# A change to a kernel

A Trainium2 kernel in raw Bass. Each change is traced through the code before it is run; then its result is given, and at the end why.

## The inputs

From the reference program:

~~~python
D_MODEL = 1024
BATCH = 1
SEQ = 256
DEPTH = 1
DEC_BATCH = 8
DEC_SEQ = 8
PAST_LEN = 2048
PAGE_SIZE = 128
N_META = 16
RET_HEADS = 4
RET_DK = D_MODEL // RET_HEADS
RET_DV = 2 * RET_DK
RET_CHUNK = 128
CONV_CH = D_MODEL
CONV_WIDTH = 31
N_EXPERTS = 16
N_GROUPS = 4
EXPERTS_PER_GROUP = N_EXPERTS // N_GROUPS
TOP_K = 2
D_EXPERT = D_MODEL
ROPE_BASE = 10000.0
LN_EPS = 1e-5
N_Q = RET_HEADS * RET_DK
N_K = RET_HEADS * RET_DK
N_V = RET_HEADS * RET_DV
N_G = RET_HEADS * RET_DV
N_GLU = 2 * CONV_CH
N_MERGE = 2 * D_MODEL
N_IN = N_Q + N_K + N_V + N_G + N_GLU + N_MERGE
SPLITS = (N_Q, N_Q + N_K, N_Q + N_K + N_V, N_Q + N_K + N_V + N_G,
          N_Q + N_K + N_V + N_G + CONV_CH, N_Q + N_K + N_V + N_G + N_GLU,
          N_Q + N_K + N_V + N_G + N_GLU + D_MODEL)
kernel_name = "retention_conformer_conv_grouped_moe_deepnorm_step"
_drawn_inputs = setup_inputs
def setup_inputs(seed: int = 0) -> dict:
    key = jax.random.key(seed)
    ks = jax.random.split(key, 24)
    f32 = jnp.float32
    beta = (8.0 * DEPTH) ** -0.25
    nrm = lambda k_, shp: jax.random.normal(k_, shp, dtype=f32)
    col_scale = jnp.ones((N_IN,), f32).at[N_Q + N_K:N_Q + N_K + N_V].set(beta)
    return {
        "x_prompt": nrm(ks[0], (BATCH, SEQ, D_MODEL)),
        "x_sample": nrm(ks[1], (DEC_BATCH, DEC_SEQ, D_MODEL)),
        "state_ret": 0.1 * nrm(ks[2], (DEPTH, DEC_BATCH, RET_HEADS, RET_DK, RET_DV)),
        "state_conv": 0.5 * nrm(ks[3], (DEPTH, DEC_BATCH, CONV_WIDTH - 1, CONV_CH)),
        "meta_tokens": nrm(ks[4], (N_META, D_MODEL)),
        "w_in": nrm(ks[5], (DEPTH, D_MODEL, N_IN)) * (D_MODEL ** -0.5) * col_scale,
        "b_in": 0.02 * nrm(ks[6], (DEPTH, N_IN)),
        "w_ret_o": nrm(ks[7], (DEPTH, N_V, D_MODEL)) * (N_V ** -0.5) * beta,
        "conv_w": nrm(ks[8], (DEPTH, CONV_WIDTH, CONV_CH)) * (CONV_WIDTH ** -0.5),
        "conv_b": 0.02 * nrm(ks[9], (DEPTH, CONV_CH)),
        "conv_ln_g": 1.0 + 0.02 * nrm(ks[10], (DEPTH, CONV_CH)),
        "conv_ln_b": 0.02 * nrm(ks[11], (DEPTH, CONV_CH)),
        "w_conv_o": nrm(ks[12], (DEPTH, CONV_CH, D_MODEL)) * (CONV_CH ** -0.5) * beta,
        "b_conv_o": 0.02 * nrm(ks[13], (DEPTH, D_MODEL)),
        "w_out": nrm(ks[14], (DEPTH, D_MODEL, D_MODEL)) * (D_MODEL ** -0.5) * beta,
        "ln1_g": 1.0 + 0.02 * nrm(ks[15], (DEPTH, D_MODEL)),
        "ln1_b": 0.02 * nrm(ks[16], (DEPTH, D_MODEL)),
        "ln2_g": 1.0 + 0.02 * nrm(ks[17], (DEPTH, D_MODEL)),
        "ln2_b": 0.02 * nrm(ks[18], (DEPTH, D_MODEL)),
        "w_router": nrm(ks[19], (D_MODEL, N_EXPERTS)) * (D_MODEL ** -0.5),
        "b_router": 0.01 * nrm(ks[20], (N_EXPERTS,)),
        "w_gate": nrm(ks[21], (DEPTH, N_EXPERTS, D_MODEL, D_EXPERT)) * (D_MODEL ** -0.5),
        "w_up": nrm(ks[22], (DEPTH, N_EXPERTS, D_MODEL, D_EXPERT)) * (D_MODEL ** -0.5),
        "w_down": nrm(ks[23], (DEPTH, N_EXPERTS, D_EXPERT, D_MODEL)) * (D_EXPERT ** -0.5) * beta,
    }
def setup_inputs(seed=0):
    import zlib
    import numpy as np
    out = dict(_drawn_inputs(seed))
    spreads = {}
    factors = {'conv_ln_g': 4.014,
     'conv_ln_b': 8.0,
     'b_conv_o': 3.886,
     'ln2_g': 8.191,
     'ln2_b': 8.308,
     'b_router': 2.851}
    for name, (base, spread) in spreads.items():
        noise = np.random.default_rng([zlib.crc32(name.encode()), seed]).standard_normal(out[name].shape)
        drawn = base * np.exp(spread * noise) if base else spread * noise
        out[name] = __import__('jax').numpy.asarray(drawn.astype(out[name].dtype))
    for name, factor in factors.items():
        out[name] = (out[name] * factor).astype(out[name].dtype)
    return out
~~~

## The kernel

This version passes the check below. Parts that the changes do not touch are left out, as marked.

~~~python
import numpy as np
import concourse.bass as bass
from concourse import mybir
from contextlib import ExitStack
D = 1024
KT = D // 128
H = 4
DK, DV = 256, 512
NB, NI = 8, 8
NS = NB * NI
NM, SEQ = 16, 256
NP = NM + SEQ
T = NS + NP
TT = 112
NT = T // TT
CW = 31
EL = NB * (CW - 1 + NI)
EXT = EL + CW - 1 + NP
NE, NG, EG = 16, 4, 4
CAP = 96
PAST = 2048
EPS = 1e-5
ALPHA = 2.0 ** 0.25
OFF = dict(q=0, k=D, v=2 * D, g=4 * D, ua=6 * D, ub=7 * D, mr=8 * D, mc=9 * D)
ATT_W = [T - i * TT for i in range(NT)]
ATT_AT = [0, ATT_W[0], ATT_W[0] + ATT_W[1]]
HQ, HKP, HKS, HGAM, HS = 0, NS, NS + NT, NS + NT + NB, NS + NT + NB + 1
TB = {}
# ... lines 29 to 34 left out
TBW = _at
VUB, VUA, VG, VCB, VCW = 0, 2, 4, 8, 10
NV = VCW + 2 * CW
VQK = NV
NVQ = NV + 4
# ... lines 40 to 53 left out
    def put(name, a):
        tab[:a.shape[0], TB[name][0]:TB[name][1]] = a
# ... lines 56 to 76 left out
    def __init__(self, before, names, times=1):
# ... lines 78 to 95 left out
    def uses_after(self):
        return [u + p * self.times for u, p in zip(self.uses0, self.per)]
    def done(self, name, it=0):
        return it * self.n + (self.base + self.at[name] + 1)
    def start(self, it=0):
        return it * self.n + self.base
    def used(self, name, it=0):
        b = self.bank[name]
        return it * self.per[b] + (self.uses0[b] + self.local[name])
    def emptied(self, name, it=0):
        b = self.bank[name]
        return it * self.per[b] + self.uses0[b]
def at_least(eng, sem, value):
    if not isinstance(value, int) or value > 0:
        eng.wait_ge(sem, value)
def alone(eng, waits_met):
    eng.sem_inc(waits_met, 1)
class Units:
    def __init__(self, before, n, times, last, tail):
        self.base = before.base + before.n * before.times if before else 0
        self.n, self.times, self.last, self.tail = n, times, last, tail
    def idx(self, u, it=0):
        return it * self.n + (self.base + u)
def program(nc, x_prompt, x_sample, state_ret, state_conv, meta_tokens, w_in, b_in, w_ret_o, conv_w, conv_b,
# ... lines 120 to 124 left out
    ALU, ACT, AX = mybir.AluOpType, mybir.ActivationFunctionType, mybir.AxisListType
# ... lines 126 to 128 left out
    with ctx:
        base = [(nc.sbuf_base + 31) // 32 * 32]
        high = [0]
        def sb(name, shape, dt=f32):
            size = 4 * int(np.prod(shape[1:]))
            t = nc.alloc_sbuf_tensor_at(name, shape, dt, offset=base[0])
            base[0] += (size + 31) // 32 * 32
            high[0] = max(high[0], base[0])
            return t
        def sem(name):
            return ctx.enter_context(nc.semaphore(name))
# ... lines 140 to 156 left out
        E = sb("E", [128, 2, EXT])
# ... lines 158 to 176 left out
        after = base[0]
# ... lines 178 to 183 left out
        u_tok = sb("u_tok", [NS, 256])
        up_tok = sb("up_tok", [CW - 1, 256])
        stats = sb("stats", [TT, NT, 6])
        mv = sb("mv", [TT, NT, 2])
# ... lines 188 to 208 left out
        MR, MH = 8, 3
        DR = 4
# ... lines 211 to 256 left out
        bank = [ctx.enter_context(nc.psum_tensor(f"bank{i}", [128, 512], f32)) for i in range(8)]
        ident = tab[:, TB["ident"][0]:TB["ident"][1]]
        PRE = Stage(None, [f"Pxt{i}" for i in range(6)] + ["Pvec", "Pbqk", "Pvec2"])
        HEAD = Stage(PRE, ["Fub0", "Fub1", "Fua0", "Fua1", "Phist0", "Phist1", "Fq0", "Fq1", "Fk0", "Fk1",
# ... lines 261 to 264 left out
        GATE = Stage(HEAD, ["Fmc0", "Fmc1", "Fmr0", "Fmr1"])
        MEAN = Stage(GATE, ["Pmean"])
        GATE1 = Stage(MEAN, ["Fmc0", "Fmc1", "Fmr0", "Fmr1"])
        VAR = Stage(GATE1, ["Pvar"])
        GATE2 = Stage(VAR, ["Fmc0", "Fmc1", "Fmr0", "Fmr1"], 2)
        CONV = Stage(GATE2, ["Fc0", "Fc1", "Fc2", "Fc3"], 2)
        WOUT = Stage(CONV, [x for n in range(2) for x in [f"-wp{n}{t}" for t in range(NT)] + [f"Pw{n}{t}" for t in range(NT)]])
        X1T = Stage(WOUT, [x for t in range(NT) for x in (f"Pxt{2 * t}", f"Pxt{2 * t + 1}", f"Plog{t}")] + ["Ppos"])
        MNAMES = [x for j in range(4) for x in (f"Fg{2 * j}", f"Fg{2 * j + 1}", f"Fu{2 * j}", f"Fu{2 * j + 1}")]
        MNAMES += [x for n in range(2) for x in [f"-dp{n}{t}" for t in range(NT)] + [f"Pd{n}{t}" for t in range(NT)]]
        MOE = Stage(X1T, MNAMES, NE)
        def expert_groups(p, following):
            return ([f"-g{p}0a", f"Fg{p}0", f"-u{p}0a", f"Fu{p}0", f"-g{p}1a", f"Fg{p}1", f"Pht{p}0"]
                    + [f"Pxt{p}{j}" for j in range(2)] * following + [f"-u{p}1a", f"Fu{p}1", f"-d{p}0a", f"Pht{p}1", f"-d{p}1a",
                       f"Pd{p}0", f"Pd{p}1"])
        FIRST = Stage(X1T, ["Pxt0", "Pxt1"])
        PAIR = Stage(FIRST, expert_groups(0, 1) + expert_groups(1, 1), NE // 2 - 1)
        LAST = Stage(PAIR, expert_groups(0, 1) + expert_groups(1, 0))
        U_HEAD = Units(None, 10, H, ["ub1", "ua1", "q1", "k1", "vp2", "v2", "g1", "g3", "wr3", "wr7"], [4])
        U_GATE = Units(U_HEAD, 2, 4, ["mc1", "mr1"], [2])
        U_CONV = Units(U_GATE, 2, 2, ["c1", "c3"], [2])
        U_WOUT = Units(U_CONV, 4, 1, ["wp02", "w02", "wp12", "w12"], [2])
        NORMS = 2 * H
        U_MOE = Units(None, 12, NE, [f"{x}{2 * j + 1}" for j in range(4) for x in "gu"] + ["dp02", "d02", "dp12", "d12"], [3, 3])
        def unit_groups(p):
            return [f"g{p}0a", f"g{p}0", f"u{p}0a", f"u{p}0", f"g{p}1a", f"g{p}1", f"u{p}1a", f"u{p}1",
                    f"d{p}0a", f"d{p}1a", f"d{p}0", f"d{p}1"]
        U_PAIR = Units(None, 24, NE // 2, unit_groups(0) + unit_groups(1), None)
        LEAD, MLEAD = 2, MR
# ... lines 294 to 337 left out
        def F_view(t, slot):
            return t[:, slot, :].rearrange("p (k n) -> p k n", k=KT)
        def T_view(t, slot):
            return t[:, slot, :].rearrange("p (k n) -> p k n", k=4)
        def samples(ap):
            return ap[:, 0:EL].rearrange("p (b w) -> p b w", b=NB)
        @block.sync
        def _(sp):
            sp.sem_inc(lo_ready, LEAD)
            sp.sem_inc(mlo_ready, MLEAD)
            for i in range(8):
                sp.sem_inc(evac[i], 1)
            sp.dma_start(tab[:], tables).then_inc(s_tab, 16)
            sp.dma_start(x_in[0:NS, 0, :], x_sample.rearrange("b i d -> (b i) d")).then_inc(s_x, 16)
            sp.dma_start(x_in[NS:NS + NM, 0, :], meta_tokens).then_inc(s_x, 16)
            sp.dma_start(x_in[NS + NM:TT, 0, :], x_prompt[0, 0:TT - NS - NM, :]).then_inc(s_x, 16)
            for t in range(1, NT):
                a = t * TT - NS - NM
                sp.dma_start(x_in[:, t, :], x_prompt[0, a:a + TT, :]).then_inc(s_x, 16)
            def unit(units, u, it, parts, view=F_view):
                c = units.idx(u, it)
                at_least(sp, lo_ready, c - 1 + LEAD)
                alone(sp, waits_met)
                slot = u % 2
                for a, b, src in parts:
                    sp.dma_start(view(raw, slot)[:, :, a:b], src).then_inc(raw_full[slot], 16)
            with sp.Fori(0, H) as h:
                for u, name in enumerate(("ub", "ua", "q", "k")):
                    unit(U_HEAD, u, h, [(0, 256, w_in_v[:, :, ds(h * 256 + OFF[name], 256)])])
                for j in range(2):
                    unit(U_HEAD, 4 + j, h, [(0, DV, w_in_v[:, 4 * j:4 * j + 4, ds(h * DV + OFF["v"], DV)])], T_view)
                for j in range(2):
                    unit(U_HEAD, 6 + j, h, [(0, 256, w_in_v[:, :, ds(h * DV + (OFF["g"] + 256 * j), 256)])])
                for j in range(2):
                    unit(U_HEAD, 8 + j, h, [(0, 512, w_ret_v[:, ds(h * 4, 4), 512 * j:512 * j + 512])], T_view)
            with sp.Fori(0, 4) as j:
                for u, name in enumerate(("mc", "mr")):
                    unit(U_GATE, u, j, [(0, 256, w_in_v[:, :, ds(j * 256 + OFF[name], 256)])])
            with sp.Fori(0, 2) as j:
                for u in range(2):
                    unit(U_CONV, u, j, [(0, 256, w_conv_v[:, :, ds(j * 512 + 256 * u, 256)])])
            for n in range(2):
                for half in range(2):
                    unit(U_WOUT, 2 * n + half, 0, [(0, 512, w_out_v[:, 4 * half:4 * half + 4, 512 * n:512 * n + 512])], T_view)
            def pair_unit(v, it):
                if v >= MR:
                    sp.wait_ge(mlo_ready, U_PAIR.idx(v, it) + (MLEAD + 1 - MR))
                    alone(sp, waits_met)
                more, v = divmod(v, 24)
                p, u = divmod(v, 12)
                w, n, half = ((w_gate, 0, u), (w_up, 0, u - 2), (w_gate, 1, u - 4), (w_up, 1, u - 6))[u // 2] if u < 8 else (w_down, u % 2, (u - 8) // 2)
                e = it * 2 + (2 * more + p)
                src = w[0][ds(e, 1)].rearrange("e (t p) n -> p (e t) n", p=128)
                sp.dma_start(T_view(mraw, v % MR), src[:, 4 * half:4 * half + 4, 512 * n:512 * n + 512]).then_inc(mraw_full[v % MR], 16)
            sp.wait_ge(mlo_done, 2)
            for v in range(MR):
# ... lines 394 to 398 left out
            sp.wait_ge(most_ready, 1)
            with sp.If(sp.value_load(most_i[0:1, 0:1], min_val=0, max_val=T) <= CAP):
                with sp.Fori(0, NE // 2 - 1) as it:
                    for v in range(MR, MR + 24):
                        pair_unit(v, it)
                for v in range(MR, 24):
                    pair_unit(v, NE // 2 - 1)
            with sp.Else():
                for i in range(MR):
                    sp.wait_ge(mraw_full[i], 16)
                with sp.Fori(0, NE) as e:
                    for u in range(12):
                        c = U_MOE.idx(u, e)
# ... lines 412 to 436 left out
        N_ROWS = 12
        @block.gpsimd
        def _(pool):
            def rows(dst, src):
                pool.dma_start(dst, src).then_inc(s_rows, 16)
# ... lines 442 to 444 left out
            rows(vrows[VUA:VUA + 2, :, :], hj(OFF["ua"], 2))
            rows(vrows[VG:VG + 4, :, :], hj(OFF["g"], 4))
            rows(vrows[VCB:VCB + 2, :, :], conv_b[0].rearrange("(h j p) -> j h p", h=H, j=2))
            for j in range(2):
                rows(vrows[VCW + j * CW:VCW + (j + 1) * CW, :, :],
                     conv_w[0].rearrange("w (h j p) -> j w h p", h=H, j=2)[j])
            rows(qkrows[:, :], b_in[0, 0:2 * D].rearrange("(a p) -> a p", p=256))
            for name, src in (("mc", b_v[OFF["mc"] // 128:OFF["mc"] // 128 + 8, :]),
                              ("mr", b_v[OFF["mr"] // 128:OFF["mr"] // 128 + 8, :]),
                              ("lng", conv_ln_g[0].rearrange("(a p) -> a p", p=128)),
                              ("lnb", conv_ln_b[0].rearrange("(a p) -> a p", p=128)),
                              ("bco", b_conv_o[0].rearrange("(a p) -> a p", p=128))):
                rows(v2rows[V2[name]:V2[name] + 8, :], src)
            pool.dma_start(wr_sb[:], w_router.rearrange("(t p) n -> p t n", p=128)).then_inc(s_wrt, 16)
            pool.dma_start(br_bc[:], b_router.rearrange("(a n) -> a n", a=1).to_broadcast([TT, NE])).then_inc(s_wrt, 16)
            pool.wait_ge(group_done, PRE.done("vec2"))
            pool.sem_inc(head_stored, 1)
            with pool.Fori(0, H) as h:
                at_least(pool, group_done, HEAD.start(h))
                alone(pool, waits_met)
                pool.dma_start(hist[:, :, :], state_conv[0].rearrange("(a b) w c -> (b w) a c", a=2)[:, :, ds(h * 256, 256)]
                               ).then_inc(hist_full, 16)
                pool.dma_start(vb[:, :], b_in[0:1, ds(h * DV + OFF["v"], DV)].to_broadcast([TT, DV])).then_inc(vb_full, 16)
                pool.dma_start(dec[:, :], decay[ds(h, 1)].rearrange("h p n -> p (h n)")).then_inc(dec_full, 16)
                for b in range(NB):
                    pool.dma_start(st[:, b, :, :], state_ret[0, b][ds(h, 1)].rearrange("h (p t) n -> p (h t) n", t=2)
                                   ).then_inc(st_full[b], 16)
                pool.wait_ge(evac[HEAD.bank["uS"]], HEAD.used("uS", h) + 1)
                alone(pool, waits_met)
                for b in range(NB):
                    pool.dma_start(new_conv_sample[0, b, CW - 1 - NI:CW - 1, ds(h * 256, 256)],
                                   u_tok[b * NI:(b + 1) * NI, :]).then_inc(u_stored, 16)
                pool.wait_ge(evac[HEAD.bank["uP"]], HEAD.used("uP", h) + 1)
                alone(pool, waits_met)
                pool.dma_start(new_conv_prompt[0, 0, :, ds(h * 256, 256)], up_tok[:, :]).then_inc(u_stored, 16)
# ... lines 480 to 506 left out
            pool.dma_start(ln_bc[:, 1, :], ln1_b.to_broadcast([TT, D])).then_inc(s_ln, 16)
            pool.dma_start(new_conv_sample[0, :, 0:CW - 1 - NI, :], state_conv[0, :, NI:CW - 1, :]).then_inc(moved_up, 16)
            pool.wait_ge(zero_ready, 1)
            for r in range(NE * CAP // 128):
# ... lines 511 to 520 left out
            pool.wait_ge(slots_ready, 2)
            with pool.If(pool.value_load(most_i[0:1, 0:1], min_val=0, max_val=T) <= CAP):
                for k in range(2):
                    for t in range(NT):
# ... lines 525 to 530 left out
                def stored(stage, p, it):
                    n = f"d{p}1"
                    pool.wait_ge(evac[stage.bank[n]], stage.used(n, it) + 1)
                    alone(pool, waits_met)
                with pool.Fori(0, NE // 2 - 1) as it:
                    for p in range(2):
                        stored(PAIR, p, it)
# ... lines 538 to 556 left out
        def _(pe):
            def group(stage, name, it, mms, begin=True, m=128, n=512):
                for out, a, b, s, e in mms:
                    i = pe.matmul(out, a, b, start=s, stop=e)
                i.then_inc(group_done, 1)
            def room(stage, name, it):
                at_least(pe, evac[stage.bank[name]], stage.used(name, it))
            def split_ready(units, u, it):
                pe.wait_ge(lo_ready, units.idx(u, it) + (1 + LEAD))
            def three(out, w_h, w_l, x_h, x_l, first, last):
                return [(out, w_h, x_h, first, False), (out, w_h, x_l, False, False), (out, w_l, x_h, False, last)]
            def f_group(stage, name, it, wh, wl, cols, xh, xl, kts=KT):
                room(stage, name, it)
                out = bank[stage.bank[name]][:, 0:T]
                mms = []
                for k in range(kts):
                    mms += three(out, wh[:, k, cols], wl[:, k, cols], xh[:, k, :], xl[:, k, :], k == 0, k == kts - 1)
                group(stage, name, it, mms)
# ... lines 575 to 588 left out
            def turn(stage, name, it, parts):
                room(stage, name, it)
                alone(pe, waits_met)
                for out, in_, n in parts:
                    i = pe.transpose(out, in_, ident[0:n, 0:n])
                i.then_inc(group_done, 1)
            def gathered_path():
                def tokens(stage, names, q, it, value):
                    pe.wait_ge(xg_full[q], value)
                    for j, name in enumerate(names):
                        b = bank[stage.bank[name]]
                        turn(stage, name, it, [(b[:, i * CAP:(i + 1) * CAP], xg_tok[:, q, (4 * j + i) * 128:(4 * j + i + 1) * 128], CAP) for i in range(4)])
                def half(stage, v, it, wit, name, kh, xh, xl):
                    pe.wait_ge(mlo_ready, U_PAIR.idx(v, wit) + (1 + MLEAD))
                    if kh == 0:
                        room(stage, name, it)
                    out = bank[stage.bank[name]][0:CAP, :]
                    wh, wl = T_view(mhi, v % MH), T_view(mlo, v % MH)
                    mms = []
                    for k in range(4):
                        kk = 4 * kh + k
                        mms += [(out, xh[:, kk, :], wh[:, k, :], kk == 0, False), (out, xh[:, kk, :], wl[:, k, :], False, False),
                                (out, xl[:, kk, :], wh[:, k, :], False, kk == KT - 1)]
                    group(stage, name, it, mms)
                def h_turn(stage, p, j, it):
                    pe.wait_ge(evac[stage.bank[f"u{p}{j}"]], stage.used(f"u{p}{j}", it) + 1)
                    alone(pe, waits_met)
                    b = bank[stage.bank[f"ht{p}{j}"]]
                    turn(stage, f"ht{p}{j}", it, [(b[:, i * CAP:(i + 1) * CAP], h_tok[:, (4 * j + i) * 128:(4 * j + i + 1) * 128], CAP) for i in range(4)])
                def evacuated(stage, name, it):
                    pe.wait_ge(evac[stage.bank[name]], stage.used(name, it) + 1)
# ... lines 620 to 642 left out
                for j in range(2):
                    evacuated(FIRST, f"xt{j}", 0)
                with pe.Fori(0, NE // 2 - 1) as it:
                    for p in range(2):
                        if p == 0:
# ... lines 648 to 652 left out
            def dense_path():
                pe.wait_ge(x1lo_ready, 6)
                with pe.Fori(0, NE) as e:
                    for u in range(12):
                        pe.wait_ge(mlo_ready, U_MOE.idx(u, e) + (1 + MLEAD))
# ... lines 658 to 665 left out
                            t_unit(MOE, half, None, [f"d{n}{t}" for t in range(NT)], e, T_view(mhi, s), T_view(mlo, s), h_hi, h_lo)
            pe.wait_ge(s_tab, 16)
            pe.wait_ge(s_x, 16 * 5)
            for t in range(NT):
                for j in range(2):
                    n = f"xt{2 * t + j}"
                    b = bank[PRE.bank[n]]
                    turn(PRE, n, 0, [(b[:, i * TT:(i + 1) * TT], x_in[:, t, (4 * j + i) * 128:(4 * j + i + 1) * 128], TT) for i in range(4)])
            pe.wait_ge(s_rows, 16 * N_ROWS)
            b = bank[PRE.bank["vec"]]
            turn(PRE, "vec", 0, [(b[:, h * NV:(h + 1) * NV], vrows[:, h, :], NV) for h in range(H)])
            b = bank[PRE.bank["bqk"]]
            turn(PRE, "bqk", 0, [(b[:, 8 * p:8 * p + 8], qkrows[:, p:256:2], 8) for p in range(2)])
            b = bank[PRE.bank["vec2"]]
            turn(PRE, "vec2", 0, [(b[:, 0:40], v2rows[:, :], 40)])
            for n in [f"xt{i}" for i in range(6)]:
                pe.wait_ge(evac[PRE.bank[n]], PRE.used(n) + 1)
            with pe.Fori(0, H) as h:
                for u, name in enumerate(("ub", "ua", "q", "k")):
                    if u == 2:
                        pe.wait_ge(hist_full, h * 16 + 16)
                        for c in range(2):
                            b = bank[HEAD.bank[f"hist{c}"]]
                            turn(HEAD, f"hist{c}", h, [(b[:, a * 120:a * 120 + 120], hist[:, a, c * 128:(c + 1) * 128], 120) for a in range(2)])
                    split_ready(U_HEAD, u, h)
                    wh, wl = F_view(hi, u % 2), F_view(lo, u % 2)
                    for m in range(2):
                        cols = slice(m * 128, (m + 1) * 128) if u < 2 else slice(m, 256, 2)
                        f_group(HEAD, f"{name}{m}", h, wh, wl, cols, xT_hi, xT_lo)
                for c in range(2):
                    pe.wait_ge(evac[HEAD.bank[f"ua{c}"]], HEAD.used(f"ua{c}", h) + 1)
                b = bank[HEAD.bank["uS"]]
                turn(HEAD, "uS", h, [(b[0:NS, c * 128:(c + 1) * 128], us[:, c, :], 128) for c in range(2)])
                b = bank[HEAD.bank["uP"]]
                turn(HEAD, "uP", h, [(b[0:CW - 1, c * 128:(c + 1) * 128], E[:, c, EXT - CW + 1:EXT], 128) for c in range(2)])
                for half in range(2):
                    split_ready(U_HEAD, 4 + half, h)
# ... lines 703 to 708 left out
                def scores(i):
                    name = f"att{i}"
                    room(HEAD, name, h)
                    out = bank[HEAD.bank[name]][0:TT, 0:ATT_W[i]]
                    group(HEAD, name, h, [(out, kr[:, p, i * TT:(i + 1) * TT], qr[:, p, i * TT:T], p == 0, p == 1) for p in range(2)])
# ... lines 714 to 766 left out
                    for m in range(4):
                        f_group(HEAD, f"wr{4 * j + m}", h, T_view(hi, j), T_view(lo, j), slice(m * 128, (m + 1) * 128), sg_hi, sg_lo, 4)
            def gates(stage, first, j):
                for u, name in enumerate(("mc", "mr")):
                    split_ready(U_GATE, u + 2 * first, j)
                    for m in range(2):
                        f_group(stage, f"{name}{m}", j, F_view(hi, u), F_view(lo, u), slice(m * 128, (m + 1) * 128), xT_hi, xT_lo)
            gates(GATE, 0, 0)
            pe.wait_ge(conv_done, 1)
            ones = tab[:, TB["mean"][0]:TB["mean"][1]]
            pe.wait_ge(evac[HEAD.bank["wr7"]], HEAD.used("wr7", H - 1) + 1)
            room(MEAN, "mean", 0)
            group(MEAN, "mean", 0, [(bank[MEAN.bank["mean"]][:, 0:T], ones, cT[:, k, :], k == 0, k == KT - 1) for k in range(KT)])
            gates(GATE1, 1, 0)
            pe.wait_ge(csq_ready, 1)
            room(VAR, "var", 0)
            group(VAR, "var", 0, [(bank[VAR.bank["var"]][:, 0:T], ones, csq[:, k, :], k == 0, k == KT - 1) for k in range(KT)])
            with pe.Fori(0, 2) as j:
                gates(GATE2, 2, j)
            pe.wait_ge(clo_ready, 1)
            with pe.Fori(0, 2) as j:
                for u in range(2):
                    split_ready(U_CONV, u, j)
                    for m in range(2):
                        f_group(CONV, f"c{2 * u + m}", j, F_view(hi, u), F_view(lo, u), slice(m * 128, (m + 1) * 128), c_hi, c_lo)
            for n in range(2):
                for half in range(2):
                    pe.wait_ge(mlo_done, half + 1)
                    split_ready(U_WOUT, 2 * n + half, 0)
                    t_unit(WOUT, half, None, [f"w{n}{t}" for t in range(NT)], 0, T_view(hi, half), T_view(lo, half), m_hi, m_lo)
            def router(t):
                for n in (2 * t, 2 * t + 1):
                    pe.wait_ge(evac[X1T.bank[f"xt{n}"]], X1T.used(f"xt{n}") + 1)
                room(X1T, f"log{t}", 0)
                out = bank[X1T.bank[f"log{t}"]]
                group(X1T, f"log{t}", 0, [(out[0:TT, 0:NE], x1T_f[:, k, t * TT:(t + 1) * TT], wr_sb[:, k, :], k == 0, k == KT - 1) for k in range(KT)])
            pe.wait_ge(s_wrt, 32)
            for t in range(NT):
# ... lines 805 to 819 left out
            pe.wait_ge(most_ready, 1)
            with pe.If(pe.value_load(most_i[0:1, 0:1], min_val=0, max_val=T) <= CAP):
                gathered_path()
            with pe.Else():
                dense_path()
        def split_hi(act, units, stage, u, it, R, RH, src, dst, full, ready, used=0):
            slot, hslot = u % R, u % RH
            act.wait_ge(full[slot], (it * (units.n // R) + ((units.base + u) // R + 1 + used)) * 16)
            if u >= RH:
                act.wait_ge(group_done, stage.done(units.last[u - RH], it))
            else:
                act.wait_ge(group_done, stage.start(it) - sum(units.tail[:RH - 1 - u]))
            act.activation(dst[:, hslot, :], src[:, slot, :], ACT.Copy).then_inc(ready, 1)
        def split_lo(dve, units, u, it, R, RH, src, h, l, hready, lready):
            dve.wait_ge(hready, units.idx(u, it) + 1)
            dve.tensor_tensor(l[:, u % RH, :], src[:, u % R, :], h[:, u % RH, :].bitcast(f32), ALU.subtract).then_inc(lready, 1)
        def took(stage, name, it=0):
            return evac[stage.bank[name]], stage.used(name, it) + 1
        @block.scalar
        def _(act):
            def S(units, stage, u, it):
                split_hi(act, units, stage, u, it, 2, 2, raw, hi, raw_full, hi_ready)
            def SM(u, it):
                split_hi(act, U_MOE, MOE, u, it, DR, MH, mraw, mhi, mraw_full, mhi_ready, 1)
            def full(stage, name, it=0):
                act.wait_ge(group_done, stage.done(name, it))
                return bank[stage.bank[name]], evac[stage.bank[name]]
            for i in range(6):
                b, e = full(PRE, f"xt{i}")
                t, j = divmod(i, 2)
                act.activation(xT_hi[:, 4 * j:4 * j + 4, t * TT:(t + 1) * TT], b[:, 0:4 * TT].rearrange("p (k n) -> p k n", k=4), ACT.Copy).then_inc(s_xhi, 1)
            b, e = full(PRE, "vec")
            act.activation(vec[:, :, 0:NV], b[:, 0:H * NV].rearrange("p (h n) -> p h n", h=H), ACT.Copy).then_inc(e, 1)
            b, e = full(PRE, "bqk")
            for p in range(2):
                i = act.activation(vec[:, :, VQK:VQK + 4].rearrange("p h (q r) -> p r q h", r=2)[:, p],
                                   b[:, 8 * p:8 * p + 8].rearrange("p (q h) -> p q h", q=2), ACT.Copy)
            i.then_inc(e, 1)
            b, e = full(PRE, "vec2")
            act.activation(vec2[:, :], b[:, 0:40], ACT.Copy).then_inc(e, 1)
            act.wait_ge(raw_full[0], 16)
            act.activation(hi[:, 0, :], raw[:, 0, :], ACT.Copy).then_inc(hi_ready, 1)
            with act.Fori(0, H) as h:
                S(U_HEAD, HEAD, 1, h)
                act.wait_ge(hv_ready, h * 2 + 2)
                for c in range(2):
                    b, e = full(HEAD, f"ub{c}", h)
                    act.activation(sub[:, c, :], b[:, 0:T], ACT.Sigmoid, bias=hv[:, VUB + c:VUB + c + 1]).then_inc(e, 1)
                S(U_HEAD, HEAD, 2, h)
                S(U_HEAD, HEAD, 3, h)
                for c in range(2):
                    b, e = full(HEAD, f"hist{c}", h)
                    act.activation(samples(E[:, c, :])[:, :, 0:CW - 1], b[:, 0:240].rearrange("p (b w) -> p b w", b=NB), ACT.Copy).then_inc(e, 1)
                for u in (4, 5):
                    S(U_HEAD, HEAD, u, h)
                act.wait_ge(head_stored, h + 1)
                b, e = full(HEAD, "uS", h)
                act.activation(u_tok[:, :], b[0:NS, 0:256], ACT.Copy).then_inc(e, 1)
                b, e = full(HEAD, "uP", h)
                act.activation(up_tok[:, :], b[0:CW - 1, 0:256], ACT.Copy).then_inc(e, 1)
                S(U_HEAD, HEAD, 6, h)
                S(U_HEAD, HEAD, 7, h)
# ... lines 882 to 909 left out
            def normalised():
                act.wait_ge(rv_ready, NORMS + 1)
                act.activation(rstd_c[:, :], rstd_c[:, :], ACT.Sqrt).then_inc(rstd_done, 1)
                for k in range(KT):
                    act.wait_ge(cn_ready, k + 1)
                    act.activation(cT[:, k, :], cT[:, k, :], ACT.Silu, scale=vec2[:, V2["lng"] + k:V2["lng"] + k + 1],
                                   bias=vec2[:, V2["lnb"] + k:V2["lnb"] + k + 1]).then_inc(csilu_ready, 1)
            def gates(stage, it, j, between=None):
                for u, (name, g) in enumerate((("mc", gc), ("mr", gr))):
                    if u and between:
                        between()
                    for m in range(2):
                        b, e = full(stage, f"{name}{m}", it)
                        k = 2 * j + m
                        act.activation(g[:, k, :], b[:, 0:T], ACT.Sigmoid, bias=vec2[:, V2[name] + k:V2[name] + k + 1]).then_inc(e, 1)
                    slot = u
                    act.wait_ge(raw_full[slot], 16 * ((U_GATE.base + 2 * j + 2 + u) // 2 + 1))
                    act.activation(hi[:, slot, :], raw[:, slot, :], ACT.Copy).then_inc(hi_ready, 1)
# ... lines 928 to 950 left out
            act.wait_ge(most_ready, 1)
            with act.If(act.value_load(most_i[0:1, 0:1], min_val=0, max_val=T) <= CAP):
                def hi_of(v, stage, it, wit):
                    act.wait_ge(mraw_full[v % MR], (wit * (24 // MR) + (v // MR + 1)) * 16)
                    if v >= MH:
                        act.wait_ge(group_done, stage.done(U_PAIR.last[v - MH], it))
                    elif stage is not FIRST:
                        act.wait_ge(group_done, stage.start(it))
                    act.activation(mhi[:, v % MH, :], mraw[:, v % MR, :], ACT.Copy).then_inc(mhi_ready, 1)
                def turned_hi(stage, name, it, dst, ready):
                    b, e = full(stage, name, it)
                    act.activation(dst, b[:, 0:4 * CAP].rearrange("p (k n) -> p k n", k=4), ACT.Copy).then_inc(ready, 1)
                def swish(stage, name, it):
                    b, e = full(stage, name, it)
                    act.activation(sgt[:, :], b[0:CAP, :], ACT.Silu).then_inc(e, 1)
# ... lines 966 to 987 left out
                for j in range(2):
                    turned_hi(FIRST, f"xt{j}", 0, xg_hi[:, 0, 4 * j:4 * j + 4, :], xghi_ready)
                with act.Fori(0, NE // 2 - 1) as it:
                    for p in range(2):
                        expert(PAIR, p, it, it, True)
                expert(LAST, 0, 0, NE // 2 - 1, True)
                expert(LAST, 1, 0, NE // 2 - 1, False)
            with act.Else():
                for i in range(MR):
                    act.wait_ge(mraw_full[i], 16)
                for i in range(6):
                    t, j = divmod(i, 2)
                    act.activation(x1T_hi[:, 4 * j:4 * j + 4, t * TT:(t + 1) * TT], x1T_f[:, 4 * j:4 * j + 4, t * TT:(t + 1) * TT], ACT.Copy).then_inc(x1hi_ready, 1)
                with act.Fori(0, NE) as e_:
                    for u in range(14):
                        if u < 12:
# ... lines 1004 to 1020 left out
        def _(dve):
            step = {"base": 0, "it": 0, "n": 0, "local": 0, "sem": dve_step}
            def count(ins):
                ins.then_inc(step["sem"], 1)
                step["local"] += 1
                return step["it"] * step["n"] + (step["base"] + step["local"])
            def link(ins):
                dve.wait_ge(step["sem"], count(ins))
            def turns(it, n):
                step.update(base=step["base"] + step["local"], it=it, n=n, local=0)
            def turns_end(times):
                assert step["local"] == step["n"], step
                step.update(base=step["base"] + step["n"] * times, it=0, n=0, local=0)
            def L(units, u, it):
                split_lo(dve, units, u, it, 2, 2, raw, hi, lo, hi_ready, lo_ready)
            def LM(u, it):
                split_lo(dve, U_MOE, u, it, DR, MH, mraw, mhi, mlo, mhi_ready, mlo_ready)
            def full(stage, name, it=0):
                dve.wait_ge(group_done, stage.done(name, it))
                return bank[stage.bank[name]], evac[stage.bank[name]]
            dve.memset(zeros[:, :], 0.0).then_inc(zero_ready, 1)
            i = dve.memset(E[:, :, EL:EL + CW - 1], 0.0)
            count(i)
            count(dve.memset(retT[:, :, :], 0.0))
# ... lines 1045 to 1055 left out
            conv_last = [None, None]
            def conv(c, h, w0, w1):
                out = cT[:, ds(h * 2 + c, 1), :].rearrange("p a n -> p (a n)")
                parts = [(out[:, NS:T], lambda w: E[:, c, EL + w:EL + w + NP]),
                         (out[:, 0:NS].rearrange("p (b i) -> p b i", b=NB), lambda w: samples(E[:, c, :])[:, :, w:w + NI])]
                for w in range(w0, w1):
                    tap = hv[:, VCW + c * CW + w:VCW + c * CW + w + 1]
                    for q, (o, src) in enumerate(parts):
                        if w == 0:
                            ins = dve.tensor_scalar(o, src(w), tap, hv[:, VCB + c:VCB + c + 1], ALU.mult, ALU.add)
                        else:
                            dve.wait_ge(dve_step, conv_last[q])
                            ins = dve.scalar_tensor_tensor(o, src(w), tap, o, ALU.mult, ALU.add)
                        conv_last[q] = count(ins)
                if w1 == CW:
                    dve.wait_ge(dve_step, conv_last[1])
            L(U_HEAD, 0, 0)
            with dve.Fori(0, H) as h:
                turns(h, 4 * CW + 2 * NT + 2)
                dve.tensor_copy(hv[:, :], vec[:, ds(h, 1), :].rearrange("p a n -> p (a n)")).then_inc(hv_ready, 1)
                dve.tensor_copy(hs[:, :], tab[:, ds(h * HS + TB["heads"][0], HS)]).then_inc(hv_ready, 1)
                dve.wait_ge(hv_ready, h * 2 + 2)
                for u in (1, 2):
                    L(U_HEAD, u, h)
                for c in range(2):
                    b, e = full(HEAD, f"ua{c}", h)
                    dve.wait_ge(*took(HEAD, f"ub{c}", h))
                    bias = hv[:, VUA + c:VUA + c + 1]
                    dve.scalar_tensor_tensor(samples(E[:, c, :])[:, :, CW - 1:CW - 1 + NI], b[:, 0:NS].rearrange("p (b i) -> p b i", b=NB),
                                             bias, sub[:, c, 0:NS].rearrange("p (b i) -> p b i", b=NB), ALU.add, ALU.mult)
                    dve.scalar_tensor_tensor(us[:, c, :], b[:, 0:NS], bias, sub[:, c, 0:NS], ALU.add, ALU.mult)
                    dve.scalar_tensor_tensor(E[:, c, EL + CW - 1:EXT], b[:, NS:T], bias, sub[:, c, NS:T], ALU.add, ALU.mult).then_inc(e, 1)
                L(U_HEAD, 3, h)
                cos, sin = tab[:, TB["cos"][0]:TB["cos"][1]], tab[:, TB["sin"][0]:TB["sin"][1]]
                for n, (name, r) in enumerate((("q", qr), ("k", kr))):
                    for m, (f0, f1) in enumerate(((cos, sin), (sin, cos))):
# ... lines 1092 to 1125 left out
                def decayed(t):
                    b, e = full(HEAD, f"att{t}", h)
                    a = slice(ATT_AT[t], ATT_AT[t] + ATT_W[t])
                    dve.tensor_tensor(att[:, a], b[0:TT, 0:ATT_W[t]], dec[:, a], ALU.mult).then_inc(e, 1)
# ... lines 1130 to 1134 left out
                decayed(2)
                conv(0, h, 23, CW)
                L(U_HEAD, 8, h)
                conv(1, h, 0, 15)
# ... lines 1139 to 1155 left out
                        dve.scalar_tensor_tensor(st[:, s, p, :], st[:, s, p, :], hs[:, HGAM:HGAM + 1], b[:, :], ALU.mult, ALU.add).then_inc(e, 1)
                for m in range(4):
                    dve.wait_ge(*took(HEAD, f"g{m}", h))
                for t in range(NT):
                    cols = slice(t * TT, (t + 1) * TT)
                    b, e = full(HEAD, f"oT{t}", h)
                    dve.tensor_tensor(sg_f[:, :, :], b[:, 0:4 * TT].rearrange("p (j n) -> p j n", j=4), rt[:, :, cols], ALU.mult).then_inc(e, 1)
                    dve.wait_ge(sghi_ready, h * NT + (t + 1))
                    dve.tensor_tensor(sg_lo[:, :, cols], sg_f[:, :, :], sg_hi[:, :, cols].bitcast(f32), ALU.subtract).then_inc(sglo_ready, 1)
                    dve.wait_ge(sglo_ready, h * NT + (t + 1))
                for m in range(8):
                    b, e = full(HEAD, f"wr{m}", h)
                    dve.tensor_tensor(retT[:, m, :], b[:, 0:T], retT[:, m, :], ALU.add).then_inc(e, 1)
                    conv(1, h, 15 + 2 * m, min(17 + 2 * m, CW))
                    if m == 4:
                        L(U_HEAD, 10, h)
                dve.wait_ge(*took(HEAD, "wr7", h))
                turns_end(H)
            dve.sem_inc(conv_done, 1)
            for v in range(1, 4):
                L(U_GATE, v, 0)
            b, e = full(MEAN, "mean")
            for k in range(KT):
                dve.tensor_tensor(cT[:, k, :], cT[:, k, :], b[:, 0:T], ALU.subtract).then_inc(csub_ready, 1)
            dve.wait_ge(csub_ready, KT)
            dve.sem_inc(e, 1)
            for v in range(4, 6):
                L(U_GATE, v, 0)
            b, e = full(VAR, "var")
            dve.tensor_scalar(rstd_c[:, :], b[:, 0:T], EPS, None, ALU.add).then_inc(e, 1)
            dve.wait_ge(*took(VAR, "var"))
            dve.reciprocal(rstd_c[:, :], rstd_c[:, :]).then_inc(rv_ready, 1)
            L(U_GATE, 6, 0)
            dve.wait_ge(rstd_done, NORMS + 1)
            for k in range(KT):
# ... lines 1191 to 1243 left out
            def wide(x):
                return x.unsqueeze(2).to_broadcast([TT, NT, NE])
# ... lines 1246 to 1254 left out
            P = gt[:, 1, :, :]
# ... lines 1256 to 1289 left out
            steps_before = dict(step)
            with dve.If(most_now <= CAP):
                def lo_of(v, wit):
                    dve.wait_ge(mhi_ready, U_PAIR.idx(v, wit) + 1)
                    dve.tensor_tensor(mlo[:, v % MH, :], mraw[:, v % MR, :], mhi[:, v % MH, :].bitcast(f32), ALU.subtract).then_inc(mlo_ready, 1)
                def turned_lo(stage, name, it, lo_, hi_, ready, value):
                    b, e = full(stage, name, it)
                    dve.wait_ge(ready, value)
                    dve.tensor_tensor(lo_, b[:, 0:4 * CAP].rearrange("p (k n) -> p k n", k=4), hi_.bitcast(f32), ALU.subtract).then_inc(e, 1)
                def hidden(stage, p, n, it):
                    b, e = full(stage, f"u{p}{n}", it)
                    dve.wait_ge(*took(stage, f"g{p}{n}", it))
                    dve.tensor_tensor(h_tok[:, 512 * n:512 * n + 512], b[0:CAP, :], sgt[:, :], ALU.mult).then_inc(e, 1)
# ... lines 1303 to 1330 left out
                dve.sem_inc(turned, 1)
                with dve.Fori(0, NE // 2 - 1) as it:
                    for p in range(2):
                        expert(PAIR, p, it, it, True)
# ... lines 1335 to 1339 left out
                for t in range(NT):
                    dve.wait_ge(gathered[t], 32)
                    for k in range(2):
                        g = gs[:, 3 + 2 * k, t:t + 1]
                        link(dve.scalar_tensor_tensor(y[:, t, :], y_back[:, 2 * t + k, :], g, y[:, t, :], ALU.mult, ALU.add))
            with dve.Else():
                steps_gathered, local_gathered = dict(step), step["local"]
                step.update(steps_before)
# ... lines 1348 to 1350 left out
                for i in range(6):
# ... lines 1352 to 1354 left out
                    dve.tensor_tensor(x1T_lo[a], x1T_f[a], x1T_hi[a].bitcast(f32), ALU.subtract).then_inc(x1lo_ready, 1)
                with dve.Fori(0, NE) as e_:
                    turns(e_, 1)
                    at_least(dve, evac[MOE.bank["d12"]], MOE.emptied("d12", e_))
                    link(dve.tensor_copy(g_e[:, :], gates[:, :, ds(e_, 1)].rearrange("p t a -> p (t a)")))
                    for u in range(14):
# ... lines 1361 to 1376 left out
                        elif v in (9, 11):
                            n = (v - 8) // 2
                            for t in range(NT):
# ... lines 1380 to 1382 left out
                                dve.scalar_tensor_tensor(o, b[0:TT, :], g_e[:, t:t + 1], o, ALU.mult, ALU.add).then_inc(e, 1)
                    turns_end(NE)
                for n in range(2):
                    for t in range(NT):
# ... lines 1387 to 1392 left out
_INS = ["x_prompt", "x_sample", "state_ret", "state_conv", "meta_tokens", "w_in", "b_in", "w_ret_o", "conv_w", "conv_b",
        "conv_ln_g", "conv_ln_b", "w_conv_o", "b_conv_o", "w_out", "ln1_g", "ln1_b", "ln2_g", "ln2_b", "w_router",
        "b_router", "w_gate", "w_up", "w_down", "tables", "decay"]
_OUTS = [((1, SEQ, D), "float32"), ((NB, NI, D), "float32"), ((1, 1, H, DK, DV), "float32"), ((1, 1, CW - 1, D), "float32"),
         ((1, NB, H, DK, DV), "float32"), ((1, NB, CW - 1, D), "float32")]
def kernel(**inputs):
    import numpy as _np
    import concourse.bacc as _bacc
    from concourse import mybir as _mybir
    from concourse.bass_utils import run_bass_kernel_spmd as _run
    nc = _bacc.Bacc("TRN2", target_bir_lowering=False, num_devices=1)
    inputs = {**inputs, **constants()}
    arrays, args = {}, []
    for name in _INS:
        a = _np.ascontiguousarray(inputs[name])
        arrays[f"in_{name}_dram"] = a
        args.append(nc.dram_tensor(f"in_{name}_dram", a.shape, _mybir.dt.from_np(a.dtype), kind="ExternalInput").ap())
    for i, (shape, dtype) in enumerate(_OUTS):
        args.append(nc.dram_tensor(f"out_{i}_dram", shape, _mybir.dt.from_np(_np.dtype(dtype)), kind="ExternalOutput").ap())
    for name in ("x_slots", "y_slots"):
        args.append(nc.dram_tensor(name, (NE * CAP, D), _mybir.dt.float32, kind="Internal").ap())
# ... lines 1414 to 1417 left out
~~~

## The check

Each version is built for the chip and then run in the instruction-level simulator with its race detector on. The run must end, and the outputs must be finite and agree with the reference within bounds. A version can fail by a data race, a semaphore race, a deadlock, NaN or inf, wrong values, a read of memory that it has not written, or a refusal by the build. The simulator fills memory that was never written with NaN and refuses most reads of bytes that still belong to an earlier tile.

## Change 1, to the kernel above

~~~diff
--- before.py
+++ after.py
@@ -361,7 +361,7 @@
                 slot = u % 2
                 for a, b, src in parts:
                     sp.dma_start(view(raw, slot)[:, :, a:b], src).then_inc(raw_full[slot], 16)
-            with sp.Fori(0, H) as h:
+            for h in range(H):
                 for u, name in enumerate(("ub", "ua", "q", "k")):
                     unit(U_HEAD, u, h, [(0, 256, w_in_v[:, :, ds(h * 256 + OFF[name], 256)])])
                 for j in range(2):
@@ -370,10 +370,10 @@
                     unit(U_HEAD, 6 + j, h, [(0, 256, w_in_v[:, :, ds(h * DV + (OFF["g"] + 256 * j), 256)])])
                 for j in range(2):
                     unit(U_HEAD, 8 + j, h, [(0, 512, w_ret_v[:, ds(h * 4, 4), 512 * j:512 * j + 512])], T_view)
-            with sp.Fori(0, 4) as j:
+            for j in range(4):
                 for u, name in enumerate(("mc", "mr")):
                     unit(U_GATE, u, j, [(0, 256, w_in_v[:, :, ds(j * 256 + OFF[name], 256)])])
-            with sp.Fori(0, 2) as j:
+            for j in range(2):
                 for u in range(2):
                     unit(U_CONV, u, j, [(0, 256, w_conv_v[:, :, ds(j * 512 + 256 * u, 256)])])
             for n in range(2):
@@ -459,7 +459,7 @@
             pool.dma_start(br_bc[:], b_router.rearrange("(a n) -> a n", a=1).to_broadcast([TT, NE])).then_inc(s_wrt, 16)
             pool.wait_ge(group_done, PRE.done("vec2"))
             pool.sem_inc(head_stored, 1)
-            with pool.Fori(0, H) as h:
+            for h in range(H):
                 at_least(pool, group_done, HEAD.start(h))
                 alone(pool, waits_met)
                 pool.dma_start(hist[:, :, :], state_conv[0].rearrange("(a b) w c -> (b w) a c", a=2)[:, :, ds(h * 256, 256)]
@@ -680,7 +680,7 @@
             turn(PRE, "vec2", 0, [(b[:, 0:40], v2rows[:, :], 40)])
             for n in [f"xt{i}" for i in range(6)]:
                 pe.wait_ge(evac[PRE.bank[n]], PRE.used(n) + 1)
-            with pe.Fori(0, H) as h:
+            for h in range(H):
                 for u, name in enumerate(("ub", "ua", "q", "k")):
                     if u == 2:
                         pe.wait_ge(hist_full, h * 16 + 16)
@@ -781,10 +781,10 @@
             pe.wait_ge(csq_ready, 1)
             room(VAR, "var", 0)
             group(VAR, "var", 0, [(bank[VAR.bank["var"]][:, 0:T], ones, csq[:, k, :], k == 0, k == KT - 1) for k in range(KT)])
-            with pe.Fori(0, 2) as j:
+            for j in range(2):
                 gates(GATE2, 2, j)
             pe.wait_ge(clo_ready, 1)
-            with pe.Fori(0, 2) as j:
+            for j in range(2):
                 for u in range(2):
                     split_ready(U_CONV, u, j)
                     for m in range(2):
@@ -859,7 +859,7 @@
             act.activation(vec2[:, :], b[:, 0:40], ACT.Copy).then_inc(e, 1)
             act.wait_ge(raw_full[0], 16)
             act.activation(hi[:, 0, :], raw[:, 0, :], ACT.Copy).then_inc(hi_ready, 1)
-            with act.Fori(0, H) as h:
+            for h in range(H):
                 S(U_HEAD, HEAD, 1, h)
                 act.wait_ge(hv_ready, h * 2 + 2)
                 for c in range(2):
@@ -1070,7 +1070,7 @@
                 if w1 == CW:
                     dve.wait_ge(dve_step, conv_last[1])
             L(U_HEAD, 0, 0)
-            with dve.Fori(0, H) as h:
+            for h in range(H):
                 turns(h, 4 * CW + 2 * NT + 2)
                 dve.tensor_copy(hv[:, :], vec[:, ds(h, 1), :].rearrange("p a n -> p (a n)")).then_inc(hv_ready, 1)
                 dve.tensor_copy(hs[:, :], tab[:, ds(h * HS + TB["heads"][0], HS)]).then_inc(hv_ready, 1)
~~~

### Trace

1. The hunks in diff order.
 - Sync engine: the `U_HEAD`, `U_GATE` and `U_CONV` load loops go from `sp.Fori` to Python `range`. They touch `raw` slots 0/1, `raw_full`, `lo_ready` and `waits_met`.
 - GpSimd: the head loop over `hist`, `vb`, `dec`, `st`, `u_tok` and `up_tok`, with `hist_full`, `vb_full`, `dec_full`, `st_full`, `u_stored`.
 - TensorE: the head loop, the `GATE2` loop and the `CONV` loop, with `group_done`, `evac` and the eight banks.
 - ScalarE: the head loop, with `hi`, `sub`, `E`, `u_tok`, `up_tok`, `hi_ready`.
 - VectorE: the head loop, with `hv`, `hs`, `cT`, `E`, `retT`, `dve_step` and the Python dictionary `step`.
 No shape, tile or allocation changes.

2. Sync loops. `c = units.idx(u, it)` is `it * self.n + (self.base + u)`, pure in its arguments. For U_HEAD, n=10 and base=0. Trip h=0, u=0 gives c=0 and a wait for `c - 1 + LEAD` = 1, already met by `sp.sem_inc(lo_ready, LEAD)`. Trip h=1, u=0 gives c=10 and a wait for 11; trip h=3, u=9 gives c=39 and a wait for 40. U_GATE has base 40, so j=0 waits for 41; U_CONV has base 48. Integers give the sequence the register gave. Does `at_least` misbehave on an int? `if not isinstance(value, int) or value > 0` skips only values of 0 or less, and none occurs here. The slices such as `ds(h * 256 + OFF["ub"], 256)` become constants: h=3 reaches 768+7168 to 8192, inside its column block. Closed.

3. GpSimd loop. `at_least(pool, group_done, HEAD.start(h))` is `it * self.n + self.base`, positive after PRE. `HEAD.used("uS", h)` is `it * per + uses0 + local`. The `hist` refill at h=1 waits for every HEAD group of trip 0, as before. Neither `start` nor `used` alters the Stage, so four traced copies give the four values of the register form. The lines left out inside this loop cannot be checked.

4. TensorE loops. `room`, `split_ready` and `hist_full` (`h * 16 + 16`: 16, 32, 48, 64) are functions of h. `scores` is redefined each trip, so a call inside its own trip reads that trip's h. `U_CONV.idx(u, j)` is 48 to 51, with waits of 51 to 54. `gates(GATE2, 2, j)` passes j=0, 1 with units 4 and 5 offset by 2j, giving indices 44 to 47. No mutable counter appears. Closed on the printed lines.

5. ScalarE loop. `split_hi` waits for `(it * (units.n // R) + ((units.base + u) // R + 1 + used)) * 16`. For h=1, u=1 this is (5+0+1)*16 = 96, the sixth fill of slot 1. `hv_ready` is awaited at 2, 4, 6, 8. Nothing accumulates in Python here. Closed on the printed lines.

6. VectorE loop. Here a Python counter exists, so the question is whether tracing the body four times changes it. `turns` does `step.update(base=step["base"] + step["local"], it=it, n=n, local=0)`. `count` returns `step["it"] * step["n"] + (step["base"] + step["local"])` after adding one to `local`. `turns_end(H)` does `step.update(base=step["base"] + step["n"] * times, it=0, n=0, local=0)`.
 Where does `turns_end(H)` stand? It follows `dve.wait_ge(*took(HEAD, "wr7", h))` at the indentation of `turns(h, ...)`, and `dve.sem_inc(conv_done, 1)` comes back one level. It is therefore in the body. Under `Fori` the body is traced once and it adds all four trips at once. Under `range` it runs four times.

7. The numbers by hand. `n = 4 * CW + 2 * NT + 2` = 124+6+2 = 132. Call the count before the loop B (some of its increments are in left-out lines).
 - Trip h=0: base=B, it=0. The k-th counted instruction returns B+k, and the semaphore also reaches B+k. The assertion `step["local"] == step["n"]` holds as it did. `turns_end(4)` leaves base = B+528. The semaphore really stands at B+132.
 - Trip h=1: base=B+528, it=1, n=132. The k-th count returns 132+B+528+k = B+660+k. The semaphore can only reach B+132+k.
 - Trip h=2: base=B+1056, so B+1320+k is returned against B+264+k.
 - Trip h=3: base=B+1584, so B+1980+k against B+396+k.
 So from h=1 each returned value is 528 or more above the attainable one.

8. Does anything wait on those values? In `conv`, `dve.wait_ge(dve_step, conv_last[q])` stands before each tap with w above 0, and `conv_last[q] = count(ins)`. In trip h=1, `conv(1, h, 0, 15)` issues two w=0 instructions and then, at w=1, waits for B+660+k while only B+132+k or so has been signalled. `conv(0, h, 23, CW)` precedes it, and its first wait uses a value from this trip's earlier taps, so the stall comes there at the latest. Left-out lines may hold an earlier link.

9. Could some other increment lift `dve_step` by 528? `count` attaches one per instruction through `step["sem"]`, set to `dve_step`; the remaining ones on VectorE sit behind the blocked wait in the same queue. No other printed engine increments it. The missing counts cannot arrive.

10. Could a race or wrong value come first? Trip 0 has the old values exactly. In trip 1 the VectorE waits are too large, never too small, so they loosen no order. The other engines then stop too: ScalarE and TensorE need `evac` and `lo_ready` increments that VectorE no longer makes. No build-time count assertion printed fails, since `local` equals 132 every trip.

11. Weighing: the sync, GpSimd, TensorE and ScalarE rewrites close because their indices are pure functions of the trip. The VectorE rewrite does not: `turns_end(H)` inside the body adds 528 per traced trip on top of `it * n`. On every schedule the second head leaves VectorE waiting on its own semaphore for a count it cannot reach. The forecast is a hang.

Verdict before the run: it deadlocks (chance of passing: 2 in 100).

### Result

The version deadlocked.

~~~text
DeadlockException: Deadlock detected!
simulate(): machine quiescent with 19 timeline(s) still parked — deadlock:
  core 0 I-214: parked on SemWait { wait: SyncWait { sync_type: semaphore, id: 112, ant_name: Some("lo_ready"), wait_mode: sem_ge_imm, wait_value: Some(19), wait_reg: None }, receive_overhead_ns: 0 }
  core 0 I-2279: parked on SemWait { wait: SyncWait { sync_type: semaphore, id: 106, ant_name: Some("evac5"), wait_mode: sem_ge_imm, wait_value: Some(14), wait_reg: None }, receive_overhead_ns: 12 }
  core 0 I-6493: parked on SemWait { wait: SyncWait { sync_type: semaphore, id: 100, ant_name: Some("group_done"), wait_mode: sem_ge_imm, wait_value: Some(88), wait_reg: None }, receive_overhead_ns: 8 }
  core 0 I-7808: parked on SemWait { wait: SyncWait { sync_type: semaphore, id: 161, ant_name: Some("dve_step"), wait_mode: sem_ge_imm, wait_value: Some(664), wait_reg: None }, receive_overhead_ns: 7 }
[cut]
~~~

## Trying a fix

Steps 6 to 8 found it: `turns_end(H)` runs in every traced trip. I-7808, parked on `dve_step` at 664, fits step 7's B+660+k with B+k = 4. A repair must count each copy as one trip, adding neither `it * n` nor three extra trips.

~~~diff
--- before.py
+++ after.py
@@ -1072,5 +1072,5 @@
             L(U_HEAD, 0, 0)
             for h in range(H):
-                turns(h, 4 * CW + 2 * NT + 2)
+                turns(0, 4 * CW + 2 * NT + 2)
                 dve.tensor_copy(hv[:, :], vec[:, ds(h, 1), :].rearrange("p a n -> p (a n)")).then_inc(hv_ready, 1)
                 dve.tensor_copy(hs[:, :], tab[:, ds(h * HS + TB["heads"][0], HS)]).then_inc(hv_ready, 1)
@@ -1171,5 +1171,5 @@
                         L(U_HEAD, 10, h)
                 dve.wait_ge(*took(HEAD, "wr7", h))
-                turns_end(H)
+                turns_end(1)
             dve.sem_inc(conv_done, 1)
             for v in range(1, 4):
~~~

Trip h now starts at base B + 132h with `it` 0, so its k-th count is B + 132h + k, exactly what `dve_step` reaches; after four trips the base is B + 528, as the looped form left it. The assertion still sees 132. The remaining risk is a left-out line that reads `step` differently, or a second fault hidden behind the hang; the printed indices of the other engines give no sign of one. Chance of passing: 92 in 100.

The patched version passed the check.

The pass confirms that the two patched lines cure the hang with every loop of the change still unrolled. It gives up no overlap or part of the change, and the assertion on 132 still runs each trip. No run tests either line alone, and the patched version was not run on a chip. Another place to mend is around the loop: one `turns` before it with four trips' counts, and one `turns_end(1)` after it. Nor must a repair drop `it * n`, as the text before the patch says: with `turns(h, ...)` kept, `turns_end(0)` in the first three trips and `turns_end(H)` in the last give the same targets. Neither form was run.

## Why change 1 failed

The rule comes from the code: a `dve_step` target must be at least the number of increments issued up to and including the instruction waited for, which is what `count` is meant to return, and no more than the number issued ahead of the wait. Under `Fori` the body was traced once, so `it * n` in `count` supplied the trip and `turns_end(H)` moved the base past all four trips. That protected these lines.

On a chip (not run) the wait is equally unmeetable; the Trainium skill's hang-debugging page names unsatisfiable semaphore waits as a cause.

The trace in hindsight. The forecast was right. Steps 6 and 7 decided it.

Step 8 rested partly on left-out lines for the place of the first blocked wait. The message narrows it: the memsets of `E` and `retT` are both counted before the loop, so B is at least 2 and k is 1 or 2. The wait is for the first or second counted instruction of trip 1, ahead of the printed `conv(0, h, 23, CW)`, likely in left-out lines. Step 10's expectation that the other engines stop too is borne out by the parked `evac5`, `group_done` and `lo_ready` waits.

To carry over. When a runtime loop is unrolled into a Python loop, check each trace-time counter in the body, above all one that advances by all trips at once: here `turns_end(H)` ran four times, and recomputing the semaphore targets of the second trip shows the fault.
